# A change to a kernel

A Trainium2 kernel in raw Bass for eight cores. Each change is traced through the code before it is run; then its result is given, and at the end why.

## The inputs

From the reference program:

~~~python
D_MODEL = 2048
BATCH = 1
SEQ = 512
DEPTH = 1
D_MIX = D_MODEL
D_ATTN = D_MIX // 2
D_CONV = D_MIX - D_ATTN
ATTN_HEAD_DIM = 64
ATTN_VALUE_DIM = 2 * ATTN_HEAD_DIM
N_ATTN_HEADS = D_ATTN // ATTN_VALUE_DIM
QK_COLS = N_ATTN_HEADS * 2 * ATTN_HEAD_DIM
V_COLS = N_ATTN_HEADS * ATTN_VALUE_DIM
GLU_COLS = 2 * D_CONV
D_IN_PROJ = 2 * QK_COLS + V_COLS + GLU_COLS
CONV_WIDTH = 31
QUERY_BLOCK = 128
REL_BUCKETS = 32
REL_MAX_EXACT = REL_BUCKETS // 2
REL_MAX_DISTANCE = 128
PEER_HEADS = 8
PEER_N_KEYS = 128
PEER_N_EXPERTS = PEER_N_KEYS * PEER_N_KEYS
PEER_KEY_DIM = 256
PEER_HALF_DIM = PEER_KEY_DIM // 2
PEER_TOPK = 16
PEER_TOKEN_BLOCK = 128
LN_EPS = 1e-5
DEEPNORM_ALPHA = (2.0 * DEPTH) ** 0.25
DEEPNORM_BETA = (8.0 * DEPTH) ** -0.25
kernel_name = "hybrid_diffattn_conformer_peer_deepnorm"
_drawn_inputs = setup_inputs
def setup_inputs(seed: int = 0) -> dict:
    key = jax.random.key(seed)
    ks = jax.random.split(key, 24)
    f32 = jnp.float32
    nrm = lambda k, shape: jax.random.normal(k, shape, f32)
    L = DEPTH
    return {
        "x": nrm(ks[0], (BATCH, SEQ, D_MODEL)),
        "w_in": nrm(ks[1], (L, D_MODEL, D_IN_PROJ)) * D_MODEL ** -0.5,
        "b_glu": 0.02 * nrm(ks[2], (L, GLU_COLS)),
        "conv_w": nrm(ks[3], (L, CONV_WIDTH, D_CONV)) * CONV_WIDTH ** -0.5,
        "conv_b": 0.02 * nrm(ks[4], (L, D_CONV)),
        "conv_ln_g": 1.0 + 0.02 * nrm(ks[5], (L, D_CONV)),
        "conv_ln_b": 0.02 * nrm(ks[6], (L, D_CONV)),
        "lambda_q1": 0.1 * nrm(ks[7], (L, ATTN_HEAD_DIM)),
        "lambda_k1": 0.1 * nrm(ks[8], (L, ATTN_HEAD_DIM)),
        "lambda_q2": 0.1 * nrm(ks[9], (L, ATTN_HEAD_DIM)),
        "lambda_k2": 0.1 * nrm(ks[10], (L, ATTN_HEAD_DIM)),
        "subln_g": 1.0 + 0.02 * nrm(ks[11], (L, ATTN_VALUE_DIM)),
        "rel_bias": 0.1 * nrm(ks[12], (REL_BUCKETS, N_ATTN_HEADS)),
        "w_out": nrm(ks[13], (L, D_MIX, D_MODEL)) * (D_MIX ** -0.5) * DEEPNORM_BETA,
        "ln1_g": 1.0 + 0.02 * nrm(ks[14], (L, D_MODEL)),
        "ln1_b": 0.02 * nrm(ks[15], (L, D_MODEL)),
        "peer_wq": nrm(ks[16], (L, D_MODEL, PEER_HEADS * PEER_KEY_DIM)) * D_MODEL ** -0.5,
        "peer_keys": nrm(ks[17], (L, PEER_HEADS, 2, PEER_N_KEYS, PEER_HALF_DIM)) * PEER_HALF_DIM ** -0.5,
        "peer_u": nrm(ks[18], (L, PEER_N_EXPERTS, D_MODEL)) * D_MODEL ** -0.5,
        "peer_v": nrm(ks[19], (L, PEER_N_EXPERTS, D_MODEL)) * DEEPNORM_BETA,
        "ln2_g": 1.0 + 0.02 * nrm(ks[20], (L, D_MODEL)),
        "ln2_b": 0.02 * nrm(ks[21], (L, D_MODEL)),
    }
def setup_inputs(seed=0):
    import zlib
    import numpy as np
    out = dict(_drawn_inputs(seed))
    spreads = {}
    factors = {'b_glu': 2.91,
     'conv_ln_g': 2.832,
     'conv_ln_b': 3.117,
     'lambda_q2': 3.453,
     'lambda_k2': 5.172,
     'ln2_g': 8.247,
     'ln2_b': 7.945,
     'lambda_q1': 3.561,
     'lambda_k1': 4.627,
     'subln_g': 2.932}
    for name, (base, spread) in spreads.items():
        noise = np.random.default_rng([zlib.crc32(name.encode()), seed]).standard_normal(out[name].shape)
        drawn = base * np.exp(spread * noise) if base else spread * noise
        out[name] = __import__('jax').numpy.asarray(drawn.astype(out[name].dtype))
    for name, factor in factors.items():
        out[name] = (out[name] * factor).astype(out[name].dtype)
    return out
~~~

## The kernel

This version passes the check below. Parts that the changes do not touch are left out, as marked.

~~~python
import math
from contextlib import ExitStack
import numpy as np
import concourse.bass as bass
from concourse import mybir
from concourse.alu_op_type import AluOpType as ALU
F32 = mybir.dt.float32
F32R = mybir.dt.float32r
U32 = mybir.dt.uint32
ACT = mybir.ActivationFunctionType
AX_X = mybir.AxisListType.X
CORES = 8
P = 128
T = 512
OWN = T // CORES
D = 2048
KT = D // P
CB = 512
# ... lines 19 to 31 left out
TOPK = 16
# ... lines 33 to 37 left out
QK_COLS = HEADS * 2 * DH
V_COL0 = 2 * QK_COLS
GLU_COL0 = V_COL0 + HEADS * 2 * DH
BV = OWN - 1 + T
HALF = D // 2
LAST_CUTS = (0, CB, CB + CB // 2, HALF)
LK, UK = 4, 2
RAW_SLOTS = 6
HI_SLOTS = 6
KEY_SLOTS = 4
SLOT_BYTES = LK * 512 * 4
LATE_KEY_SLOTS = 2
ROOMS = RAW_SLOTS + KEY_SLOTS + 6 + LATE_KEY_SLOTS
BLOCK_UNITS = KT // UK
LOADS = ("KGGGGG" * 2 + "KGG" + "GQ" * 4 + "K" + "QQKQQKKK" + "O" * 5 + "XOXVVXVVXVVVVOO" + "A" * 8 + "W" * 16)
UNITS = len(LOADS) * LK // UK
def query_tile(r):
    return (0, 8, 4, 12)[r // 2] + r % 2 * UK
def value_part(n):
    return n // 2 % 2, n // 4 * 2 + n % 2
def at(kind, n):
    return 2 * [l for l, k in enumerate(LOADS) if k == kind][n // 2] + n % 2
def unit(u):
    return LOADS[u // 2], 2 * LOADS[:u // 2].count(LOADS[u // 2]) + u % 2
U_WQ = at("W", 0)
WIDE = [u for u in range(UNITS) if unit(u)[0] in "GKX"]
# ... lines 64 to 71 left out
CONV_BANK, LOGIT_BANK, TURN_BANK = 4, 6, 7
PX_BANKS = (0, 1)
PX_KEPT = 8
PV_BANK = 7
AT_BANK = 6
ACC = (5, 4, 3, 2)
X1_BANKS = (6, 7, 0, 1)
LN_BANK = 3
QP_BANKS = (0, 1)
# ... lines 81 to 89 stand in the diff
GATES_LATER = 3
FIRST_ROWS = 4
FIRST_LATE = U_WQ + 12
def bucket_ranges():
    out = [[] for _ in range(BUCKETS)]
    for n in range(T):
        b = n
        if n >= MAX_EXACT:
            b = MAX_EXACT + int(math.log(n / MAX_EXACT) / math.log(MAX_DISTANCE / MAX_EXACT) * (BUCKETS - MAX_EXACT))
            b = min(b, BUCKETS - 1)
        out[b].append(n)
    return [(o[0], o[-1]) if o else None for o in out]
def follow(kind, n):
# ... lines 103 to 109 stand in the diff
    slots = []
    for l in range(UNITS // 2):
        slots.append(min(range(ROOMS), key=lambda s: free[s]))
        free[slots[-1]] = 2 * l + 1
# ... lines 114 to 125 stand in the diff
    def __call__(self, ins):
        self.total += 1
        return ins.then_inc(self.sem, 1)
# ... lines 129 to 135 stand in the diff
    top = [BASE]
    def place(name, shape, dt, at=None):
        size = (int(np.prod(shape[1:])) * 4 + 31) // 32 * 32
        if at is None:
            at = top[0]
            top[0] += size
        assert at + size <= END, (name, at + size - END)
        return nc.alloc_sbuf_tensor_at(name, shape, dt, offset=at), at, at + size
    def fixed(name, shape, dt):
        return place(name, shape, dt)[0]
    actT, ACTT = place("actT", [P, KT, 2, T], F32R)[:2]
    RAW = place("rows", [P, RAW_SLOTS, LK, CB], F32)[1]
    hi, HI, HI_END = place("hi", [P, HI_SLOTS, UK, CB], F32R)
    kT, KT_AT, _ = place("kT", [P, HEADS, T], F32)
    pT_hi, PT, _ = place("pT_hi", [P, T // P, HEADS * OWN], F32R)
    pT_lo, _, PT_END = place("pT_lo", [P, T // P, HEADS * OWN], F32R)
    qs, MISC, _ = place("qs", [P, CB], F32)
    glu_raw = fixed("glu_raw", [CONV_T, 2, CB], F32)
# ... lines 154 to 156 left out
    x_tail, X_TAIL, MOMENTS_END = place("x_tail", [P, KT, TAIL], F32)
    MOMENTS = X_TAIL + KT * OWN * 4
    mixT = place("mixT", [P, KT, OWN], F32, X_TAIL)[0]
    ex, EX, EX_END = place("ex", [P, 2, T], F32)
    bias_t, BIAS, BIAS_END = place("bias_t", [P, 2, T], F32)
# ... lines 162 to 165 left out
    pars = fixed("pars", [P, CT * CH_PAR + HALO + 1 + T], F32)
# ... lines 167 to 169 left out
    pad_s = pars[:, CT * CH_PAR + HALO + 1:CT * CH_PAR + HALO + 1 + T]
# ... lines 171 to 176 left out
    conv_mu, e_ = place("conv_mu", [P, OWN], F32, MISC + CB * 4)[0::2]
# ... lines 178 to 187 left out
    x_rest, e_ = place("x_rest", [P, KT, REST], F32, KT_AT)[0::2]
    assert e_ <= PT_END
# ... lines 190 to 195 left out
    assert e_ <= EX_END
    PX = ACTT + (KEY_SLOTS + LATE_KEY_SLOTS) * SLOT_BYTES
    pxT = place("pxT", [P, PX_KEPT, HEADS * OWN], F32, PX)[0]
    homes = ([RAW + n * SLOT_BYTES for n in range(RAW_SLOTS)] + [ACTT + n * SLOT_BYTES for n in range(KEY_SLOTS)]
             + [MISC, KT_AT, KT_AT + SLOT_BYTES, QBLK, EX]
             + [ACTT + (KEY_SLOTS + n) * SLOT_BYTES for n in range(LATE_KEY_SLOTS)] + [PT + SLOT_BYTES])
    assert MISC + SLOT_BYTES <= PR_END and EX + SLOT_BYTES <= BIAS_END and QBLK + SLOT_BYTES <= CONV_END
    assert KT_AT + 2 * SLOT_BYTES <= PT
    raw = [place(f"raw{n}", [P, LK, CB], F32, home)[0] for n, home in enumerate(homes)]
    raw_low = [place(f"raw_low{n}", [P, LK, CB], F32R, home)[0] for n, home in enumerate(homes)]
    x1T = place("x1T", [P, KT, OWN], F32, HI)[0]
    x1 = place("x1", [P, D], F32, HI + 2 * UK * CB * 4)[0]
    gb2, e_ = place("gb2", [P, 2, HALF], F32, HI + 4 * UK * CB * 4)[0::2]
    assert e_ <= HI_END and wide_before(at("X", 2)) % HI_SLOTS == 2 and wide_before(at("X", 4)) % HI_SLOTS == 4
    keysT = place("keysT", [P, 2 * PH, NK], F32, PX + SLOT_BYTES)[0]
    gb1 = place("gb1", [P, 2, HALF], F32, PT)[0]
    junk = place("junk", [P, D], F32, PT)[0]
    assert PT + 2 * SLOT_BYTES == PT_END
# ... lines 214 to 221 left out
    assert e_ + 4 * 32 <= PX + SLOT_BYTES
    assert HI + KT * OWN * 4 == HI + UK * CB * 4
    sq_junk, e_ = place("sq_junk", [P, HEADS // 2, P], F32, HI + UK * CB * 4)[0::2]
    attn, e_ = place("attn", [P, DC // 2], F32, e_)[0::2]
    assert e_ <= HI + 2 * UK * CB * 4
    qs2 = place("qs2", [P, 2, CB], F32, HI + UK * CB * 4)[0]
# ... lines 228 to 235 left out
    pick_f, e_ = place("pick_f", [P, 2, TOPK], F32, e_)[0::2]
    ij, e_ = place("ij", [P, 2, TOPK], F32, e_)[0::2]
    name_f, e_ = place("name_f", [P, TOPK], F32, e_)[0::2]
    gate, e_ = place("gate", [P, SLOTS], F32, e_)[0::2]
    gsum, e_ = place("gsum", [P, 2], F32, e_)[0::2]
    idx, e_ = place("idx", [P, SLOTS], U32, e_)[0::2]
    dots, e_ = place("dots", [P, SLOTS], F32, e_)[0::2]
    gelu, e_ = place("gelu", [P, SLOTS], F32, e_)[0::2]
    assert e_ <= MOMENTS_END
# ... lines 245 to 250 stand in the diff
    with ctx:
# ... lines 252 to 260 stand in the diff
        unit_used = sem("unit_used")
        par_in = sem("par_in")
        consts = sem("consts")
        bv_built, bias_out = sem("bv_built"), sem("bias_out")
        bias_ok = sem("bias_ok")
        bias_in = [sem(f"bias_in{s}") for s in range(2)]
        lam_step, lam_exp = sem("lam_step"), sem("lam_exp")
        kT_ok, kT_late = sem("kT_ok"), sem("kT_late")
        glu_out, gate_sig = sem("glu_out"), sem("gate_sig")
        glu_step = sem("glu_step")
# ... lines 271 to 295 left out
        def wait_low(eng, u):
            eng.wait_ge(unit_lo, wide_before(u) + 1)
# ... lines 298 to 305 left out
        def unit_rows(u, slots):
            l, k0 = u * UK // LK, u * UK % LK
            return slots[slot_of[l]][:, k0:k0 + UK, :]
        def unit_raw(u):
            return unit_rows(u, raw)
        def unit_low(u):
            return unit_rows(u, raw_low)
        block = ctx.enter_context(nc.Block())
        @block.sync
        def _(sp):
            def source(l):
                if LOADS[l] == "X":
                    return x_loads[LOADS[:l].count("X")]
                return weights[l - LOADS[:l].count("X")]
            def load(l):
                s = slot_of[l]
                if load_before[l] is not None:
                    sp.wait_ge(unit_used, 2 * load_before[l] + 2)
                elif homes[s] == MISC:
# ... lines 325 to 349 stand in the diff
            store_half(sp, 0)
            sp.wait_ge(y_out, 6 * 16)
        @block.gpsimd
        def _(pool):
            nc.gpsimd.memset(ident[:, :], 0.0).then_inc(consts, 1)
            nc.gpsimd.memset(ones[:, :], 1.0).then_inc(consts, 1)
            nc.gpsimd.memset(pair_sum[:, :], 0.0).then_inc(consts, 1)
            nc.gpsimd.iota(iota_top[:, :], pattern=[[1, TOPK]], base=0, channel_multiplier=0,
                           allow_small_or_imprecise_dtypes=True).then_inc(consts, 1)
# ... lines 359 to 370 left out
            def last_columns():
                pool.wait_ge(gb2_in, 16)
                pool.wait_ge(y_z, 1)
                cols = slice(LAST_CUTS[2], HALF)
# ... lines 375 to 377 left out
            def gather(table, slots, arrived, j):
                s = j % len(slots)
                if j < len(slots):
                    pool.wait_ge(unit_used, 2 * max(l for l in range(UNITS // 2) if slot_of[l] == slots[s]) + 2)
                nc.gpsimd.indirect_dma_start(row_buffer(slots[s]), None, table[0],
                                             bass.IndirectOffsetOnAxis(idx[:, j:j + 1], 0)).then_inc(arrived[s], 16)
            def gather_u(j):
                if j % TOPK == 0 and j or j == 1:
                    pool.wait_ge(idx_ok, j // TOPK + 1)
                if j >= len(u_slots):
                    pool.wait_ge(dot_ok, j - len(u_slots) + 1)
                gather(peer_u, u_slots, u_in, j)
            def gather_v(j):
# ... lines 391 to 396 stand in the diff
            pool.wait_ge(idx_first, 1)
            gather_u(0)
            gather_v(0)
            for j in range(1, FIRST_ROWS):
                gather_u(j)
            u, v = FIRST_ROWS, 1
            while v < SLOTS:
                if u < SLOTS:
                    gather_u(u)
                    u += 1
                ready = u - 1 if u < SLOTS else SLOTS
                for _ in range(min(2, ready - v)):
                    gather_v(v)
                    v += 1
# ... lines 411 to 423 stand in the diff
                if n >= HI_SLOTS:
# ... lines 425 to 431 stand in the diff
                act.wait_ge(rest_in[i], 16)
                kts = slice(*PARTS[i])
                nc.scalar.activation(actT[:, kts, 0, 0:REST], x_rest[:, kts, :], ACT.Copy).then_inc(rest_hi, 1)
            def keep_keys(n, heads):
                act.wait_ge(unit_used, at("K", n) + 1)
                for h in heads:
                    nc.scalar.activation(kT[:, h, :], psum[:, K_BANKS[h % 4], :], ACT.Copy).then_inc(kT_ok, 1)
            def keep_glu(i, part):
                act.wait_ge(unit_used, at("G", (2 * i + part + 1) * BLOCK_UNITS - 1) + 1)
                if i:
                    act.wait_ge(glu_t, part + 1)
                nc.scalar.activation(glu_raw[:, part, :], psum[0:CONV_T, GLU_BANKS[2 * i + part], :], ACT.Copy).then_inc(glu_out, 1)
# ... lines 444 to 451 left out
            def keep_queries(b):
                act.wait_ge(unit_used, at("Q", b * BLOCK_UNITS + BLOCK_UNITS - 1) + 1)
                if b:
                    act.wait_ge(q_t, 1)
                nc.scalar.activation(qs[:, :], psum[:, Q_BANKS[b], :], ACT.Copy, scale=DH ** -0.5).then_inc(qs_ok, 1)
            def conv_mean():
                act.wait_ge(cl_sum, 1)
                nc.scalar.activation(conv_mu[:, :], psum[:, CONV_BANK, 0:OWN], ACT.Copy, scale=1.0 / DC).then_inc(cl_mu, 1)
# ... lines 460 to 470 left out
            def load_bias(h):
                for m in range(2):
                    act.dma_start(bias_t[m * OWN:(m + 1) * OWN, h % 2, :],
                                  bass.AP(bias_rows, h * BV, [[1, OWN], [1, T]])).then_inc(bias_in[h % 2], 16)
# ... lines 475 to 487 left out
            def keep_map(h):
                act.wait_ge(p_ps, h + 1)
                nc.scalar.activation(pT_hi[:, :, h * OWN:(h + 1) * OWN], psum[:, TURN_BANK, 0:4 * OWN].rearrange("p (k t) -> p k t", k=4),
                                     ACT.Copy).then_inc(p_hi, 1)
            def keep_px(n):
# ... lines 493 to 495 left out
                else:
                    act.wait_ge(unit_used, at("X", 2 * b + 1) + 1)
                if n >= PX_KEPT:
                    act.wait_ge(unit_used, at("V", 4 * (b - 2) + 3) + 1)
                nc.scalar.activation(pxT[:, n % PX_KEPT, :], psum[:, PX_BANKS[n % len(PX_BANKS)], :], ACT.Copy).then_inc(px_ok, 1)
            def head_squares():
                nc.scalar.activation(ms[:, 0:1], rsum[:, 0:1], ACT.Sqrt).then_inc(ms_ok, 1)
                act.wait_ge(ms_ok, 1)
                act.wait_ge(unit_used, at("V", KT - 1) + 1)
# ... lines 505 to 509 left out
            def keep_attn():
                act.wait_ge(attn_t, 1)
                nc.scalar.activation(mixT[:, 0:HEADS, :], psum[:, AT_BANK, :].rearrange("p (k t) -> p k t", k=HEADS),
                                     ACT.Copy, scale=sub_g).then_inc(mix_attn, 1)
            def load_residual():
                act.wait_ge(unit_used, at("X", 3) + 1)
                act.dma_start(x1[:, HALF:D], x_own).then_inc(own_in, 16)
            def load_last_norm():
                act.wait_ge(unit_used, at("X", 5) + 1)
                act.dma_start(gb2[:, :, :], gb_second).then_inc(gb2_in, 16)
            def load_first_norm():
                act.wait_ge(unit_used, at("X", 7) + 1)
                act.dma_start(gb1[:, :, :], gb_first).then_inc(gb1_in, 16)
            def load_sub_keys():
                act.wait_ge(unit_used, at("V", KT - 1) + 1)
# ... lines 525 to 528 left out
            def last_norm():
# ... lines 530 to 533 left out
                cols = slice(LAST_CUTS[2], HALF)
                nc.scalar.activation(y[:, cols], psum[:, ACC[1], LAST_CUTS[2] - CB:HALF - CB], ACT.Identity,
                                     scale=y_own[2][:, :], bias=y_own[3][:, :]).then_inc(y_z, 1)
            def keep_x1T(b):
                act.wait_ge(x1_t, b + 1)
                both = x1T[:, :, :].rearrange("p (h b k) t -> p b k h t", h=2, b=2)
                nc.scalar.activation(both[:, b, :, :, :], psum[:, X1_BANKS[b], :].rearrange("p (k h t) -> p k h t", k=4, h=2),
                                     ACT.Copy).then_inc(x1T_ok, 1)
            def x1_copy():
                act.wait_ge(ln_y, 2)
                act.wait_ge(x1_t, 2)
                nc.scalar.activation(x1[OWN:P, HALF:D], x1[OWN:P, 0:HALF], ACT.Copy).then_inc(x1_twin, 1)
                nc.scalar.activation(x1[0:OWN, HALF:D], x1[OWN:P, 0:HALF], ACT.Copy).then_inc(x1_twin, 1)
                act.wait_ge(x1_twin, 2)
                nc.scalar.activation(x1[OWN:P, 0:HALF], x1[0:OWN, 0:HALF], ACT.Copy).then_inc(x1_twin, 1)
            def keep_queries2(g):
                act.wait_ge(unit_used, U_WQ + (g + 1) * BLOCK_UNITS)
                nc.scalar.activation(qs2[:, g % 2, :], psum[:, ACC[g], :], ACT.Copy).then_inc(qs2_ok, 1)
# ... lines 552 to 555 left out
            def load_parameters():
                for dst, src in ((rel_t[:, :], rel_bias_t), (lam_in[:, :, :], lam_rows), (pars[:, :], par)):
                    act.dma_start(dst, src).then_inc(par_in, 16)
# ... lines 559 to 562 left out
            def then(kind, n, task, *args):
                after[at(kind, n)].append(lambda: task(*args))
            def when_used(kind, n, task, *args):
                after[follow(kind, n)].append(lambda: task(*args))
            then("G", 1, load_parameters)
            then("G", 10, store_bias)
            then("G", 11, lambda_exp)
            when_used("G", 7, keep_glu, 0, 0)
            when_used("K", 2, gate_sigmoid, 0)
            when_used("K", 3, first_biases)
            when_used("G", 15, keep_glu, 0, 1)
            then("G", 27, keep_glu, 1, 0)
# ... lines 575 to 617 left out
            for u in range(UNITS):
                window_parts(u, tail_high, rest_high)
                if u in WIDE:
                    high(u)
                for task in after.get(u, ()):
# ... lines 623 to 629 left out
                        gate_exp(g)
            nc.scalar.activation(ms[:, 1:2], ms[:, 0:1], ACT.Sqrt)
            last_norm()
            store_half(act, 1)
        @block.tensor
        def _(pe):
            def parts(u):
                return hi[:, wide_before(u) % HI_SLOTS, :, :], unit_low(u)
            def key_unit(u, r):
# ... lines 639 to 646 stand in the diff
                        for n, (wi, ai) in enumerate(PRODUCTS):
                            last = nc.tensor.matmul(psum[:, K_BANKS[c], :], w[wi][:, kk, c * P:(c + 1) * P], actT[:, kt, ai, :],
                                                    start=(kt == 0 and n == 0), stop=(kt == KT - 1 and n == 2))
                last.then_inc(unit_used, 1)
            def key_pair_unit(u, pair, r):
                w = [p.rearrange("p j (h c) -> p (j h) c", h=2) for p in parts(u)]
                for kk in range(2 * UK):
                    kt = r * 2 * UK + kk
                    for c in range(2):
                        if kt == 0:
                            pe.wait_ge(kT_ok, 2 * pair + c + 1)
                        for n, (wi, ai) in enumerate(PRODUCTS):
                            last = nc.tensor.matmul(psum[:, K_BANKS[2 * pair + c], :], w[wi][:, kk, c * P:(c + 1) * P], actT[:, kt, ai, :],
                                                    start=(kt == 0 and n == 0), stop=(kt == KT - 1 and n == 2))
                last.then_inc(unit_used, 1)
            def glu_unit(u, b, r):
# ... lines 663 to 670 stand in the diff
                        last = nc.tensor.matmul(psum[0:CONV_T, GLU_BANKS[b], :], actT[:, kt, ai, T - CONV_T:T], w[wi][:, kk, :],
                                                start=(kt == 0 and n == 0), stop=(kt == KT - 1 and n == 2))
                last.then_inc(unit_used, 1)
            def own_unit(u, kt0, bank, lhs, first, end):
                w = unit_raw(u)
                l = u * UK // LK
                pe.wait_ge(raw_in[slot_of[l]], 16 * slot_of[:l + 1].count(slot_of[l]))
                for kk in range(UK):
                    last = nc.tensor.matmul(psum[kk * OWN:(kk + 1) * OWN, bank, :], lhs(kt0 + kk), w[:, kk, :], start=first, stop=end)
# ... lines 680 to 687 stand in the diff
            def map_unit(u, b, r):
                if r % 2 == 0:
                    return
                if b == 0:
                    pe.wait_ge(p_lo, HEADS)
                for c in range(4):
                    n = 4 * b + c
                    bank = PX_BANKS[n % len(PX_BANKS)]
                    if n >= len(PX_BANKS):
                        pe.wait_ge(px_ok, n - len(PX_BANKS) + 1)
                    for kk in range(LK):
                        v = u - 1 + kk // UK
                        wide = (hi[:, wide_before(v) % HI_SLOTS, kk % UK, c * P:(c + 1) * P], unit_low(v)[:, kk % UK, c * P:(c + 1) * P])
                        for m, (wi, ai) in enumerate(PRODUCTS):
                            last = nc.tensor.matmul(psum[:, bank, :], wide[wi], (pT_hi, pT_lo)[ai][:, kk, :],
                                                    start=(kk == 0 and m == 0), stop=(kk == LK - 1 and m == 2))
                            if c == 3 and m == 2 and kk % UK == UK - 1:
# ... lines 705 to 707 left out
            def value_unit(u, b, r):
                w = unit_raw(u)
                l = u * UK // LK
# ... lines 711 to 715 left out
                pe.wait_ge(raw_in[slot_of[l]], 16 * slot_of[:l + 1].count(slot_of[l]))
                for kk in range(UK):
                    kt = r * UK + kk
                    if b == 0:
                        pe.wait_ge(px_ok, kt + 1)
                    for c in range(4):
                        h = 4 * b + c
                        last = nc.tensor.matmul(psum[c % 2 * OWN:(c % 2 + 1) * OWN, PV_BANK, h // 2 * P:(h // 2 + 1) * P],
                                                pxT[:, kt % PX_KEPT, h * OWN:(h + 1) * OWN], w[:, kk, c * P:(c + 1) * P],
                                                start=False, stop=(kt == KT - 1 and h >= HEADS - 2))
                last.then_inc(unit_used, 1)
            def rows_unit(u, part, b, r):
                w = unit_raw(u)
                l = u * UK // LK
# ... lines 730 to 734 left out
                pe.wait_ge(raw_in[slot_of[l]], 16 * slot_of[:l + 1].count(slot_of[l]))
# ... lines 736 to 739 left out
            def wq_unit(u, i, r):
                if i == 0:
                    pe.wait_ge(x1T_ok, r // 4 + 1)
                own_unit(u, query_tile(r), ACC[i], lambda kt: x1T[:, kt, :], r == 0, r == BLOCK_UNITS - 1)
# ... lines 744 to 771 left out
            def turn_maps(h):
# ... lines 773 to 777 left out
                for k in range(T // P):
# ... lines 779 to 817 left out
            def then(kind, n, task, *args):
                after[at(kind, n)].append(lambda: task(*args))
            then("K", 2, glu_transposes, 0, 0)
            then("G", 19, glu_transposes, 0, 1)
            then("G", 27, glu_transposes, 1, 0)
# ... lines 823 to 856 left out
            for u in range(UNITS):
                if u == 0:
                    pe.wait_ge(first_lo, 1)
                elif u in WIDE:
                    wait_low(pe, u)
                kind, n = unit(u)
                if kind == "G":
                    glu_unit(u, n // BLOCK_UNITS, n % BLOCK_UNITS)
                elif kind == "K" and n < BLOCK_UNITS:
                    key_unit(u, n)
                elif kind == "K":
                    key_pair_unit(u, (n - BLOCK_UNITS) // 4, n % 4)
                elif kind == "Q":
                    query_unit(u, n // BLOCK_UNITS, n % BLOCK_UNITS)
                elif kind == "X":
                    map_unit(u, n // 2, n)
                elif kind == "V":
                    value_unit(u, *value_part(n))
                elif kind == "W":
                    wq_unit(u, n // BLOCK_UNITS, n % BLOCK_UNITS)
                else:
                    rows_unit(u, "OA".index(kind), n // CT, n % CT)
# ... lines 879 to 881 left out
            def add_rows(j):
                pe.wait_ge(spread_ok, j + 1)
                pe.wait_ge(v_in[j % len(v_slots)], 16 * (j // len(v_slots) + 1))
                for b in range(2):
                    for h in range(2):
                        last = nc.tensor.matmul(psum[h * OWN:(h + 1) * OWN, ACC[b], :], spread[:, j % SPREADS, :],
                                                row_buffer(v_slots[j % len(v_slots)])[:, (2 * h + b) * CB:(2 * h + b + 1) * CB],
# ... lines 889 to 901 left out
            for b in range(2):
                for h in range(2):
                    nc.tensor.matmul(psum[h * OWN:(h + 1) * OWN, ACC[b], :], alpha_id[:, 0:OWN],
                                     x1[0:OWN, (2 * h + b) * CB:(2 * h + b + 1) * CB], start=True, stop=False)
            for j in range(SLOTS):
                add_rows(j)
                if j == SLOTS - 3:
                    keep_clock(10, QP_BANKS[0])
# ... lines 910 to 923 stand in the diff
                                        ALU.subtract).then_inc(unit_lo, 1)
            def tail_low(i):
                dve.wait_ge(tail_hi, i + 1)
                kts = slice(*PARTS[i])
                nc.vector.tensor_tensor(actT[:, kts, 1, REST:T], x_tail[:, kts, :], actT[:, kts, 0, REST:T].bitcast(F32),
                                        ALU.subtract).then_inc(tail_lo, 1)
            def rest_low(i):
                dve.wait_ge(rest_hi, i + 1)
                kts = slice(*PARTS[i])
                nc.vector.tensor_tensor(actT[:, kts, 1, 0:REST], x_rest[:, kts, :], actT[:, kts, 0, 0:REST].bitcast(F32),
                                        ALU.subtract).then_inc(rest_lo, 1)
            def bias_by_distance():
                dve.wait_ge(par_in, PARAMS)
                nc.vector.memset(bv[:, 0:OWN - 1], MASKED)
                nc.vector.tensor_copy(bv[:, OWN - 1:OWN - 1 + MAX_EXACT], rel_t[:, 0:MAX_EXACT])
                for b, span in enumerate(bucket_ranges()):
                    if b >= MAX_EXACT and span:
                        n = span[1] - span[0] + 1
                        last = nc.vector.tensor_copy(bv[:, OWN - 1 + span[0]:OWN - 1 + span[0] + n],
                                                     bass.AP(rel_t, b, [[BUCKETS, HEADS], [0, n]]))
# ... lines 944 to 949 left out
            def map_signs():
                dve.wait_ge(lam_exp, 1)
                nc.vector.tensor_tensor(neg_lam[:, :], lam_s[:, 1:2], lam_s[:, 0:1], ALU.subtract).then_inc(lam_step, 1)
# ... lines 953 to 958 left out
            def glu_value(i):
                half = slice(4 * i, 4 * i + 4)
# ... lines 961 to 969 left out
            def conv_taps(i, t0, t1):
                half = slice(4 * i, 4 * i + 4)
# ... lines 972 to 989 left out
            def query_blocks(b):
# ... lines 991 to 993 left out
                for m in range(2):
                    rows = slice(m * DH, (m + 1) * DH)
# ... lines 996 to 999 left out
            def sum_tiles(src):
                return nc.vector.reduce_sum(conv_s[:, 0 if src is conv_y else 1, :], src[:, :, :].rearrange("p c t -> p t c"), AX_X)
# ... lines 1002 to 1007 left out
            def conv_centre():
                dve.wait_ge(cl_mu, 1)
                nc.vector.tensor_tensor(conv_y[:, :, :], conv_y[:, :, :], over_channels(conv_mu), ALU.subtract).then_inc(cl_sub, 1)
# ... lines 1011 to 1015 left out
            def softmax_start(h):
# ... lines 1017 to 1020 left out
                row = bass.AP(bias_t, h % 2 * T + T - 1, [[2 * T, P], [-1, T]])
# ... lines 1022 to 1031 left out
            def map_low(h):
                dve.wait_ge(p_hi, h + 1)
                heads = slice(h * OWN, (h + 1) * OWN)
                nc.vector.tensor_tensor(pT_lo[:, :, heads], psum[:, TURN_BANK, 0:4 * OWN].rearrange("p (k t) -> p k t", k=4),
                                        pT_hi[:, :, heads].bitcast(F32), ALU.subtract).then_inc(p_lo, 1)
            def keep_late_keys():
                dve.wait_ge(unit_used, at("K", 15) + 1)
# ... lines 1039 to 1051 left out
            def add_mix(b):
                cols = x1[:, b * CB:(b + 1) * CB]
                dve.wait_ge(unit_used, at("A", CT * b + CT - 1) + 1)
                dve.wait_ge(own_in, 16)
                nc.vector.scalar_tensor_tensor(cols, x1[:, HALF + b * CB:HALF + (b + 1) * CB], ALPHA, psum[:, ACC[b], :],
# ... lines 1057 to 1059 left out
            def first_norm():
# ... lines 1061 to 1066 left out
                step(nc.vector.tensor_tensor(ln_dev[:, :], ln_mv[:, 0:1], mean, ALU.subtract))
# ... lines 1068 to 1073 left out
                for b in range(2):
                    cols = slice(b * CB, (b + 1) * CB)
                    step.wait(b)
                    step(nc.vector.scalar_tensor_tensor(x1[:, cols], x1[:, cols], ln_mean[:, :], gb1[:, 0, cols], ALU.subtract, ALU.mult))
# ... lines 1078 to 1107 left out
            def route_head(g):
# ... lines 1109 to 1113 left out
                first = bass.AP(top_v, 0, [[2 * TOPK, P], [1, TOPK], [0, TOPK]])
                second = bass.AP(top_v, TOPK, [[2 * TOPK, P], [0, TOPK], [1, TOPK]])
                route(nc.vector.tensor_tensor(cand[:, 0, :].rearrange("p (a b) -> p a b", a=TOPK), first, second, ALU.add))
# ... lines 1117 to 1140 left out
                s = slice(g * TOPK, (g + 1) * TOPK)
                known = 1 if g == 0 else 0
                nc.vector.tensor_copy(idx[:, g * TOPK + known:(g + 1) * TOPK], name_f[:, known:]).then_inc(idx_ok, 1)
                nc.vector.tensor_tensor(gate[:, s], best_v[:, 0, :], bass.AP(best_v, 0, [[TOPK, P], [0, TOPK]]),
                                        ALU.subtract).then_inc(diff_ok, 1)
# ... lines 1146 to 1153 left out
            def dot(j):
# ... lines 1155 to 1158 left out
                nc.vector.scalar_tensor_tensor(junk[:, :], row_buffer(u_slots[s]), 1.0, x1[:, :], ALU.mult, ALU.mult,
# ... lines 1160 to 1168 left out
            def then(kind, n, task, *args):
                after[at(kind, n)].append(lambda: task(*args))
            def when_used(kind, n, task, *args):
                after[follow(kind, n)].append(lambda: task(*args))
            then("G", 6, bias_by_distance)
            then("G", 7, lambda_sums)
            then("G", 13, map_signs)
            then("G", 23, glu_value, 0)
            then("G", 25, conv_taps, 0, 0, 4)
            then("G", 27, conv_taps, 0, 4, 8)
            then("G", 29, conv_taps, 0, 8, 12)
            then("G", 31, conv_taps, 0, 12, 14)
# ... lines 1181 to 1227 left out
            for u in range(FIRST_LATE):
                window_parts(u, tail_low, rest_low)
# ... lines 1230 to 1265 left out
            last(nc.vector.tensor_tensor(y_own[0][:, :], y_mv[:, 0:1], mean, ALU.subtract))
# ... lines 1267 to 1274 left out
            for n in range(2):
                cols = slice(LAST_CUTS[n], LAST_CUTS[n + 1])
                if n == 1:
                    dve.wait_ge(y_z, 1)
                last(nc.vector.scalar_tensor_tensor(y[:, cols], psum[:, ACC[n], 0:LAST_CUTS[n + 1] - LAST_CUTS[n]], y_mv[:, 0:1], gb2[:, 0, cols],
                                                    ALU.subtract, ALU.mult))
                last.wait()
                nc.vector.scalar_tensor_tensor(y[:, cols], y[:, cols], y_own[2][:, :], gb2[:, 1, cols], ALU.mult, ALU.add).then_inc(y_cols, 1)
def in_slot_order(rows):
    return rows.reshape(-1, P, rows.shape[1]).transpose(1, 0, 2).reshape(P, LK * CB)
def weight_loads(w_in, w_out, wq):
    loads = []
    for l, kind in enumerate(LOADS):
        n = 2 * LOADS[:l].count(kind)
        b, r = divmod(n, BLOCK_UNITS)
        w, col = w_in, 0
        if kind == "X":
            continue
        if kind == "G":
            b, col = (2, 0, 3, 1)[b], GLU_COL0
        elif kind == "K" and n < BLOCK_UNITS:
            col = QK_COLS
        elif kind == "K":
            row, col = n % 4 * LK * P, QK_COLS + CB + (n - BLOCK_UNITS) // 4 * CB // 2
            loads.append(in_slot_order(w[row:row + 2 * LK * P, col:col + CB // 2]))
            continue
        elif kind == "V":
            (b, r), col = value_part(n), V_COL0
        elif kind in "OA":
            b, r = divmod(n, CT)
            tiles = [w_out[(kt + (CT if kind == "O" else 0)) * P:][:P, h * HALF + b * CB:][:, :CB] for kt in (r, r + 1) for h in range(2)]
            loads.append(in_slot_order(np.concatenate(tiles)))
            continue
        row, col = r * UK * P, col + b * CB
        if kind == "W":
            w, row = wq, query_tile(r) * P
        loads.append(in_slot_order(w[row:row + LK * P, col:col + CB]))
    return np.stack(loads)
def kernel(x, w_in, b_glu, conv_w, conv_b, conv_ln_g, conv_ln_b, lambda_q1, lambda_k1, lambda_q2, lambda_k2, subln_g,
# ... lines 1314 to 1316 left out
    x = np.asarray(x)[0]
    def twice_by_halves(g, b):
        both = np.stack([np.asarray(g)[0], np.asarray(b)[0]]).reshape(2, 2, HALF)
        return np.repeat(both.transpose(1, 0, 2), OWN, axis=0)
    channels = np.concatenate([np.asarray(conv_w)[0], np.asarray(conv_b), np.asarray(conv_ln_g), np.asarray(conv_ln_b),
                               np.asarray(b_glu)[0].reshape(2, DC)]).reshape(CH_PAR, CT, P).transpose(2, 1, 0).reshape(P, CT * CH_PAR)
    by_pairs = np.asarray(peer_wq).reshape(D, 2, PH // 2, CB // 2).transpose(0, 2, 1, 3).reshape(D, D)
    shared = {
        "weights": weight_loads(np.asarray(w_in)[0], np.asarray(w_out)[0], by_pairs), "peer_u": peer_u, "peer_v": peer_v,
        "lam_rows": np.broadcast_to(np.concatenate([np.asarray(a) for a in (lambda_q1, lambda_k1, lambda_q2, lambda_k2)]), (P, 4, DH)),
        "gb_first": twice_by_halves(ln1_g, ln1_b), "gb_second": twice_by_halves(ln2_g, ln2_b),
        "rel_bias_t": np.asarray(rel_bias).T,
# ... lines 1329 to 1334 stand in the diff
        window = np.zeros((T, D), np.float32)
        window[first:] = x[:(c + 1) * OWN]
        turned = window.T.reshape(KT, P, T).transpose(1, 0, 2)
        pad_row = np.zeros(T, np.float32)
        pad_row[T - first:] = MASKED
        valid = np.zeros(T, np.float32)
        valid[first:] = 1.0
# ... lines 1342 to 1348 stand in the diff
    args = {n: nc.dram_tensor(n, a.shape, F32, kind="ExternalInput").ap() for n, a in in_maps[0].items()}
    out = nc.dram_tensor("out", (OWN, D), F32, kind="ExternalOutput").ap()
    layer(nc, out=out, **args)
    result = run_bass_kernel_spmd(nc, in_maps, core_ids=list(range(CORES)))
    return np.concatenate([result.results[c]["out"] for c in range(CORES)])[None]
~~~

## The check

Each version is built for the chip and then run in the instruction-level simulator with its race detector on. The run must end, and the outputs must be finite and agree with the reference within bounds. A version can fail by a data race, a semaphore race, a deadlock, NaN or inf, wrong values, a read of memory that it has not written, or a refusal by the build. The simulator fills memory that was never written with NaN and refuses most reads of bytes that still belong to an earlier tile.

## Change 1, to the kernel above

~~~diff
--- before.py
+++ after.py
@@ -81,9 +81,12 @@
 SC_BANKS = (6, 7)
 TAIL = 96
 REST = T - TAIL
-PARTS = ((0, 2), (2, 4), (4, 8), (8, 12), (12, 16))
+STAGED = 2 * UK
+PARTS = ((4, 16), (4, 8), (8, 12), (12, 16))
 LAST_REST = ("G", 20)
-PART_AT = {("K", 0): 0, ("K", 1): 1, ("G", 2): 2, ("G", 4): 3, ("G", 6): 4, ("K", 2): 2, ("K", 4): 3, ("K", 6): 4}
+TAIL_AT = ("G", 0)
+REST_AT = {("K", 2): 1, ("K", 4): 2, ("K", 6): 3}
+FIRST_SLOT, STAGE_SLOTS = 1, (0, 2)
 SLOTS = 4 * TOPK
 SPREADS = 8
 ROUTE_AFTER = {1: 8, 2: 14, 3: 22}
@@ -103,7 +106,7 @@
     v = at(kind, n)
     w = wide_before(v) + HI_SLOTS
     return WIDE[w] if w < len(WIDE) else max(v, WIDE[-1])
-FREE_AT = ([-1] * RAW_SLOTS + [at("K", 12 + n // 2) for n in range(KEY_SLOTS)]
+FREE_AT = ([-1, -3, -1] + [-2] * (RAW_SLOTS - 3) + [at("K", 12 + n // 2) for n in range(KEY_SLOTS)]
            + [at("O", 0)] + [at("O", 3)] * 3 + [at("O", 7)] + [at("K", 14)] * LATE_KEY_SLOTS + [at("X", 7)])
 def load_slots():
     free = list(FREE_AT)
@@ -114,12 +117,10 @@
     before = [max((k for k in range(l) if slots[k] == slots[l]), default=None) for l in range(len(slots))]
     return slots, before
 def window_parts(u, tail, rest):
-    kind, n = unit(u)
-    i = PART_AT.get((kind, n))
-    if i is not None and (kind == "G" or n < 2):
-        tail(i)
-    if i is not None and kind == "K":
-        rest(i)
+    if unit(u) == TAIL_AT:
+        tail(0)
+    if unit(u) in REST_AT:
+        rest(REST_AT[unit(u)])
 class Steps:
     def __init__(self, eng, sem):
         self.eng, self.sem, self.total = eng, sem, 0
@@ -129,7 +130,7 @@
     def wait(self, behind=0):
         if self.total > behind:
             self.eng.wait_ge(self.sem, self.total - behind)
-def layer(nc, x_tailT, x_restT, x_loads, x_own, par, lam_rows, weights, rel_bias_t,
+def layer(nc, first_rows, x_tailT, x_restT, x_loads, x_own, par, lam_rows, weights, rel_bias_t,
           gb_first, keys_t, peer_u, peer_v, gb_second, out):
     bias_rows = nc.dram_tensor("bias_rows", [HEADS, BV], F32, kind="Internal")
     BASE, END = 16512, 229344
@@ -245,6 +246,14 @@
     slot_of, load_before = load_slots()
     ring = sorted(range(ROOMS), key=lambda s: max(l for l in range(UNITS // 2) if slot_of[l] == s))
     u_slots, v_slots = ring[0:1] + ring[2:5], ring[1:2] + ring[5:]
+    assert slot_of[0] == FIRST_SLOT and tuple(slot_of[4:6]) == STAGE_SLOTS
+    stages = [place(f"stage{n}", [P, D], F32, RAW + FIRST_SLOT * SLOT_BYTES + (2 * n - 1) * UK * CB * 4)[0] for n in range(2)]
+    def stage_x(kt):
+        n = kt // UK
+        col = ((n + n + kt % UK) * CB) if n else kt * CB
+        return stages[n][:, col:col + CB]
+    def stage_w(n):
+        return stages[n][:, (1 - n) * UK * CB:(2 - n) * UK * CB].rearrange("p (j c) -> p j c", j=UK)
     def row_buffer(s):
         return raw[s][:, :, :].rearrange("p j c -> p (j c)")
     ctx = ExitStack()
@@ -252,9 +261,11 @@
         psum = ctx.enter_context(nc.psum_tensor("psum", [P, 8, CB], F32))
         def sem(name):
             return ctx.enter_context(nc.semaphore(name))
-        tail_in, rest_in = ([sem(f"{n}_in{i}") for i in range(len(PARTS))] for n in ("tail", "rest"))
+        tail_in, rest_in = sem("tail_in"), [sem(f"rest_in{i}") for i in range(len(PARTS))]
+        stage_in = [sem(f"stage_in{n}") for n in range(2)]
+        stage_hi, stage_lo, stage_own = sem("stage_hi"), sem("stage_lo"), sem("stage_own")
         tail_hi, tail_lo, rest_hi, rest_lo = sem("tail_hi"), sem("tail_lo"), sem("rest_hi"), sem("rest_lo")
-        first_in, first_hi, first_lo = [sem(f"first_in{n}") for n in range(UK)], sem("first_hi"), sem("first_lo")
+        first_hi, first_lo = sem("first_hi"), sem("first_lo")
         raw_in = [sem(f"raw_in{s}") for s in range(ROOMS)]
         unit_hi = sem("unit_hi")
         unit_lo = sem("unit_lo")
@@ -325,25 +336,24 @@
                     sp.wait_ge(cl_mul, 1)
                 elif homes[s] == EX:
                     sp.wait_ge(p_ps, HEADS)
+                elif s in STAGE_SLOTS:
+                    sp.wait_ge(stage_lo, 2 + UK * STAGE_SLOTS.index(s))
+                    sp.wait_ge(stage_own, STAGE_SLOTS.index(s) + 1)
                 elif s >= RAW_SLOTS:
                     sp.wait_ge(unit_used, FREE_AT[s] + 1)
                 sp.dma_start(row_buffer(s), source(l)).then_inc(raw_in[s], 16)
-            def load_x(i, dst, src, arrived):
+            def load_tail(i):
                 k0, k1 = PARTS[i]
-                sp.dma_start(dst[:, k0:k1, :], src[:, k0:k1, :]).then_inc(arrived[i], 16)
+                sp.dma_start(x_tail[:, k0:k1, :], x_tailT[:, k0:k1, :]).then_inc(tail_in, 16)
             def load_rest(i):
-                if i < len(PARTS) - 1:
-                    load_x(i, x_rest, x_restT, rest_in)
+                k0, k1 = PARTS[i]
+                sp.dma_start(x_rest[:, k0:k1, :], x_restT[:, k0:k1, :]).then_inc(rest_in[i], 16)
             def load_window(u):
-                window_parts(u, lambda i: load_x(i, x_tail, x_tailT, tail_in), load_rest)
+                window_parts(u, load_tail, lambda i: None if i == len(PARTS) - 1 else load_rest(i))
                 if unit(u) == LAST_REST:
-                    load_x(len(PARTS) - 1, x_rest, x_restT, rest_in)
-            load_window(0)
-            for n in range(UK):
-                tile = slice(n * CB, (n + 1) * CB)
-                sp.dma_start(row_buffer(slot_of[0])[:, tile], source(0)[:, tile]).then_inc(first_in[n], 16)
-            load_window(1)
-            sp.dma_start(row_buffer(slot_of[0])[:, UK * CB:], source(0)[:, UK * CB:]).then_inc(raw_in[slot_of[0]], 16)
+                    load_rest(len(PARTS) - 1)
+            for n in range(2):
+                sp.dma_start(stages[n][:, :], first_rows[n]).then_inc(stage_in[n], 16)
             for l in range(1, UNITS // 2):
                 load_window(2 * l)
                 load(l)
@@ -391,6 +401,13 @@
                 if j >= len(v_slots):
                     pool.wait_ge(v_used, j - len(v_slots) + 1)
                 gather(peer_v, v_slots, v_in, j)
+            def stage_own_rows(n):
+                pool.wait_ge(stage_in[n], 16)
+                for kt in range(n * UK, (n + 1) * UK):
+                    last = nc.gpsimd.tensor_copy(x_tail[:, kt, TAIL - OWN:TAIL], stage_x(kt)[:, T - OWN:T])
+                last.then_inc(stage_own, 1)
+            stage_own_rows(0)
+            stage_own_rows(1)
             pool.wait_ge(par_in, PARAMS)
             for h in range(HEADS):
                 mask_bias(h)
@@ -411,13 +428,22 @@
             last_columns()
         @block.scalar
         def _(act):
+            def stage_high(kts):
+                for kt in kts:
+                    nc.scalar.activation(actT[:, kt, 0, :], stage_x(kt), ACT.Copy).then_inc(stage_hi, 1)
             def high(u):
                 l = u * UK // LK
                 if u == 0:
-                    act.wait_ge(first_in[0], 16)
-                    nc.scalar.activation(hi[:, 0, 0, :], unit_raw(0)[:, 0, :], ACT.Copy).then_inc(first_hi, 1)
-                    act.wait_ge(first_in[1], 16)
-                    nc.scalar.activation(hi[:, 0, 1, :], unit_raw(0)[:, 1, :], ACT.Copy).then_inc(unit_hi, 1)
+                    act.wait_ge(stage_in[0], 16)
+                    stage_high([0])
+                    nc.scalar.activation(hi[:, 0, 0, :], stage_w(0)[:, 0, :], ACT.Copy).then_inc(first_hi, 1)
+                    stage_high([1])
+                    nc.scalar.activation(hi[:, 0, 1, :], stage_w(0)[:, 1, :], ACT.Copy).then_inc(unit_hi, 1)
+                    return
+                if u == 1:
+                    act.wait_ge(stage_in[1], 16)
+                    stage_high([2, 3])
+                    nc.scalar.activation(hi[:, 1, :, :], stage_w(1), ACT.Copy).then_inc(unit_hi, 1)
                     return
                 act.wait_ge(raw_in[slot_of[l]], 16 * slot_of[:l + 1].count(slot_of[l]))
                 n = wide_before(u)
@@ -425,7 +451,7 @@
                     act.wait_ge(unit_used, WIDE[n - HI_SLOTS] + 1)
                 nc.scalar.activation(hi[:, n % HI_SLOTS, :, :], unit_raw(u), ACT.Copy).then_inc(unit_hi, 1)
             def tail_high(i):
-                act.wait_ge(tail_in[i], 16)
+                act.wait_ge(tail_in, 16)
                 kts = slice(*PARTS[i])
                 nc.scalar.activation(actT[:, kts, 0, REST:T], x_tail[:, kts, :], ACT.Copy).then_inc(tail_hi, 1)
             def rest_high(i):
@@ -639,8 +665,11 @@
                 w = parts(u)
                 for kk in range(UK):
                     kt = r * UK + kk
-                    if kk == 0 and ("K", r) in PART_AT:
-                        pe.wait_ge(rest_lo, PART_AT["K", r] + 1)
+                    if kt < STAGED:
+                        pe.wait_ge(stage_lo, kt + 1)
+                    elif kk == 0 and ("K", r) in REST_AT:
+                        pe.wait_ge(rest_lo, REST_AT["K", r])
+                        pe.wait_ge(tail_lo, 1)
                     if u == 0 and kk:
                         wait_low(pe, 0)
                     for c in range(4):
@@ -663,8 +692,8 @@
                 w = parts(u)
                 for kk in range(UK):
                     kt = r * UK + kk
-                    if kk == 0 and ("G", r) in PART_AT and b == 0:
-                        pe.wait_ge(tail_lo, PART_AT["G", r] + 1)
+                    if kt == STAGED:
+                        pe.wait_ge(tail_lo, 1)
                     if b >= 2 and kt == 0:
                         pe.wait_ge(glu_out, b - 1)
                     for n, (wi, ai) in enumerate(PRODUCTS):
@@ -680,8 +709,8 @@
                 last.then_inc(unit_used, 1)
             def query_unit(u, b, r):
                 if b == 0 and r == 0:
-                    for i in range(len(PARTS)):
-                        pe.wait_ge(tail_in[i], 16)
+                    pe.wait_ge(tail_in, 16)
+                    pe.wait_ge(stage_own, 2)
                 if r == 0:
                     pe.wait_ge(glu_out, 3 + b)
                 own_unit(u, r * UK, Q_BANKS[b], lambda kt: x_tail[:, kt, TAIL - OWN:TAIL], r == 0, r == BLOCK_UNITS - 1)
@@ -910,14 +939,25 @@
             join_halves()
         @block.vector
         def _(dve):
+            def stage_low(kts):
+                for kt in kts:
+                    dve.wait_ge(stage_hi, kt + 1)
+                    nc.vector.tensor_tensor(actT[:, kt, 1, :], stage_x(kt), actT[:, kt, 0, :].bitcast(F32), ALU.subtract).then_inc(stage_lo, 1)
             def low(u):
                 if u == 0:
+                    stage_low([0])
                     dve.wait_ge(first_hi, 1)
-                    nc.vector.tensor_tensor(unit_low(0)[:, 0, :], unit_raw(0)[:, 0, :], hi[:, 0, 0, :].bitcast(F32),
+                    nc.vector.tensor_tensor(unit_low(0)[:, 0, :], stage_w(0)[:, 0, :], hi[:, 0, 0, :].bitcast(F32),
                                             ALU.subtract).then_inc(first_lo, 1)
+                    stage_low([1])
                     dve.wait_ge(unit_hi, 1)
-                    nc.vector.tensor_tensor(unit_low(0)[:, 1, :], unit_raw(0)[:, 1, :], hi[:, 0, 1, :].bitcast(F32),
+                    nc.vector.tensor_tensor(unit_low(0)[:, 1, :], stage_w(0)[:, 1, :], hi[:, 0, 1, :].bitcast(F32),
                                             ALU.subtract).then_inc(unit_lo, 1)
+                    return
+                if u == 1:
+                    stage_low([2, 3])
+                    dve.wait_ge(unit_hi, 2)
+                    nc.vector.tensor_tensor(unit_low(1), stage_w(1), hi[:, 1, :, :].bitcast(F32), ALU.subtract).then_inc(unit_lo, 1)
                     return
                 dve.wait_ge(unit_hi, wide_before(u) + 1)
                 nc.vector.tensor_tensor(unit_low(u), unit_raw(u), hi[:, wide_before(u) % HI_SLOTS, :, :].bitcast(F32),
@@ -1329,6 +1369,7 @@
         "keys_t": np.asarray(peer_keys)[0].reshape(2 * PH, NK, P).transpose(2, 0, 1),
     }
     shared = {n: np.ascontiguousarray(np.asarray(a)) for n, a in shared.items()}
+    k_first = shared["weights"][0]
     in_maps = []
     for c in range(CORES):
         first = T - (c + 1) * OWN
@@ -1342,7 +1383,9 @@
         halo_row = valid[T - CONV_T:T - OWN]
         par = np.concatenate([channels, np.broadcast_to(halo_row, (P, HALO)), np.asarray(subln_g)[0][:, None],
                               np.broadcast_to(pad_row, (P, T))], axis=1)
-        own = {"x_tailT": turned[:, :, REST:], "x_restT": turned[:, :, :REST], "x_loads": np.stack([in_slot_order(window[:, n * CB:(n + 1) * CB]) for n in range(D // CB)]),
+        first = [np.concatenate([turned[:, kt, :] for kt in range(2)] + [k_first[:, 0:UK * CB]], axis=1),
+                 np.concatenate([k_first[:, UK * CB:]] + [turned[:, kt, :] for kt in range(2, STAGED)], axis=1)]
+        own = {"first_rows": np.stack(first), "x_tailT": turned[:, :, REST:], "x_restT": turned[:, :, :REST], "x_loads": np.stack([in_slot_order(window[:, n * CB:(n + 1) * CB]) for n in range(D // CB)]),
                "x_own": x[c * OWN:(c + 1) * OWN].reshape(OWN, 2, HALF).transpose(1, 0, 2).reshape(P, HALF), "par": par}
         in_maps.append({**shared, **{n: np.ascontiguousarray(a) for n, a in own.items()}})
     nc = bacc.Bacc("TRN2", target_bir_lowering=False, num_devices=1)
~~~

### Trace

1. Hunks in order.
- Constants: `PARTS` becomes four entries; `TAIL_AT`, `REST_AT`, `STAGED = 4`, `FIRST_SLOT, STAGE_SLOTS = 1, (0, 2)` are new; `PART_AT` goes.
- `FREE_AT`: the first six entries become -1, -3, -1, -2, -2, -2.
- `window_parts`: one tail part, three rest parts.
- `layer` gains `first_rows`.
- `stages`, `stage_x`, `stage_w` lie over raw slots 0 to 2.
- Semaphores: `tail_in` is single, `stage_in`, `stage_hi`, `stage_lo`, `stage_own` are new, `first_in` goes.
- SP: the split first load goes, two stage loads come, slots 0 and 2 get waits.
- Pool: `stage_own_rows` copies into `x_tail`.
- ACT: `high(0)` and `high(1)` read the stages.
- PE: waits of `key_unit`, `glu_unit`, `query_unit`.
- DVE: `stage_low` and `low(0)`, `low(1)`.
- Host: `k_first` and `first_rows`.

2. Slot assignment. `load_slots` takes the smallest `free`. Load 0 takes slot 1 (-3), after which `free[1] = 1`. Loads 1, 2, 3 take slots 3, 4, 5 (-2). Loads 4 and 5 take 0 and 2 (-1). `free` is now 9, 1, 11, 3, 5, 7, and the other rooms hold `at("K", 12)` = 60 or more. Load 6 therefore takes slot 1. The assertion `slot_of[0] == FIRST_SLOT and tuple(slot_of[4:6]) == STAGE_SLOTS` holds.

3. Stage bytes. `SLOT_BYTES` is 8192 and `UK * CB * 4` is 4096. Stage 0 is RAW+4096 to RAW+12288: the upper half of slot 0 and the lower half of slot 1. Stage 1 is RAW+12288 to RAW+20480: the upper half of slot 1 and the lower half of slot 2. `stage_w(0)` is columns 1024:2048, slot 1's first two rows, the same bytes as `unit_low(0)`. `stage_w(1)` is columns 0:1024, slot 1's last two rows. `stage_x` gives columns 0 and 512 for kt 0, 1, and 1024 and 1536 for kt 2, 3. The host's concatenations have that order: x then weights, weights then x, 2048 columns each.

4. Do loads 4 and 5 overwrite live x rows? Load 4 waits for `stage_lo` 2 and `stage_own` 1, load 5 for 4 and 2. Each `stage_low` waited on its `stage_hi`, so ACT's read is covered too, and Pool's read is covered by `last.then_inc(stage_own, 1)`, since the Trainium skill's PSUM page calls the GpSimd queue strict FIFO and both copies keep each core on its own partitions. These are the writes that could race, and they are ordered.

5. Start-up order, checked for a cycle. ACT: x0, w row 0, x1, w row 1. DVE: x0 after `stage_hi` 1, w row 0 after `first_hi`, x1 after `stage_hi` 2, w row 1 after `unit_hi` 1. PE at u = 0 waits `first_lo`, then `stage_lo` 1 and 2. At u = 1, kt 2 and 3 wait for `stage_lo` 3 and 4. No engine waits on something later than itself.

6. Tail. `TAIL_AT` is u = 2, reached by SP's `load_window(2)`. One DMA fills kt 4 to 15, and ACT's `tail_high(0)` raises `tail_hi` to 1. `tail_low(0)` waits `tail_hi` `i + 1` = 1. PE's G units wait for `tail_lo` 1 at kt 4; kt 0 to 3 are covered since PE itself waited `stage_lo` 4 at u = 1. Own columns of kt 0 to 3 come from Pool, and `query_unit` waits `stage_own` 2. Pool and the DMA write disjoint kts.

7. Rest. K loads stand at 0, 6, 12, 23, so K2 is u = 12, K4 is 24, K6 is 46. SP issues parts 1 and 2 in `load_window(12)` and `(24)`, part 3 at G 20, u = 26. ACT's `rest_high(1)` waits `rest_in[1]` and ends with `.then_inc(rest_hi, 1)`, giving `rest_hi` = 1 at u = 12, 2 at u = 24, 3 at u = 46. PE waits `rest_lo` for `REST_AT["K", r]`, 1, 2 and 3, which matches three increments.

8. Does DVE use the same numbering? `rest_low` is not in the diff and still has `dve.wait_ge(rest_hi, i + 1)`. At u = 12 it is `rest_low(1)` and waits for 2, whereas `rest_hi` is 1. The second increment comes from ACT at u = 24. Before that ACT runs `high(23)`, wide number 23, which waits `unit_used` for `WIDE[17] + 1` = 18. PE cannot pass u = 12 without `rest_lo` 1, which DVE makes only after this wait. That closes a cycle. Even if it did not, `rest_low(3)` would wait for 4 where the printed calls give three increments in all.

9. Does ACT itself get past u = 12? `high(12)` has l = 6, slot 1, and waits `raw_in[1]` for `16 * slot_of[:7].count(1)` = 32. The removed line `.then_inc(raw_in[slot_of[0]], 16)` was the first 16. The new first rows increment `stage_in` instead, and SP's loop is `range(1, UNITS // 2)`, so load 0 never touches `raw_in[1]`. Load 6 brings it to 16. The next load into slot 1 would have to raise it, but its `sp.wait_ge(unit_used, 2 * load_before[l] + 2)` asks for 14, so units 12 and 13 must be used first. ACT stops here by a second, separate cycle.

10. Is the reload itself reachable? Load 6 waits `unit_used` 2 and PE finishes u = 0 and 1 from step 5, so it lands; then nothing raises `raw_in[1]` further.

11. Remaining places. In the host, `first` is rebound to a list after `window`, `pad_row` and `valid` have used it, and the next core resets it. `first_rows` reaches `layer` through `**args`. Pool's `tensor_copy` has SBUF operands only, which is legal. DVE's stage subtraction has both inputs starting at partition 0, so the different-quadrant case does not arise.

12. Weighing. No race or bad read appears on the way to u = 12, and the early units have all their data. At u = 12 two fixed counts are short on every schedule: `raw_in[1]` is 16 against 32, and `rest_hi` is 1 against 2. ACT, DVE, PE and SP should then wait on each other for ever. The forecast is a deadlock at the third K unit.

Verdict before the run: it deadlocks (chance of passing: 2 in 100).

### Result

The version deadlocked.

~~~text
DeadlockException: Deadlock detected!
simulate(): machine quiescent with 22 timeline(s) still parked — deadlock:
  core 0 I-1562: parked on SemWait { wait: SyncWait { sync_type: semaphore, id: 135, ant_name: Some("unit_lo"), wait_mode: sem_ge_imm, wait_value: Some(13), wait_reg: None }, receive_overhead_ns: 12 }
  core 0 I-200: parked on SemWait { wait: SyncWait { sync_type: semaphore, id: 136, ant_name: Some("unit_used"), wait_mode: sem_ge_imm, wait_value: Some(14), wait_reg: None }, receive_overhead_ns: 0 }
  core 0 I-3380: parked on SemWait { wait: SyncWait { sync_type: semaphore, id: 112, ant_name: Some("rest_hi"), wait_mode: sem_ge_imm, wait_value: Some(2), wait_reg: None }, receive_overhead_ns: 7 }
  core 0 I-362: parked on SemWait { wait: SyncWait { sync_type: semaphore, id: 142, ant_name: Some("bias_in0"), wait_mode: sem_ge_imm, wait_value: Some(32), wait_reg: None }, receive_overhead_ns: 35 }
[cut]
~~~

## Trying a fix

Steps 8 and 9 found both faults: `rest_low(1)` is parked on `rest_hi` 2, `high(12)` lacks 16 on `raw_in[1]`, and SP's `unit_used` 14 and PE's `unit_lo` 13 follow. The printed message is cut before any `raw_in` line; a repair must put both counts right.

~~~diff
--- before.py
+++ after.py
@@ -263,9 +263,10 @@
             return ctx.enter_context(nc.semaphore(name))
         tail_in, rest_in = sem("tail_in"), [sem(f"rest_in{i}") for i in range(len(PARTS))]
-        stage_in = [sem(f"stage_in{n}") for n in range(2)]
+        stage_in = [sem("stage_in0")]
         stage_hi, stage_lo, stage_own = sem("stage_hi"), sem("stage_lo"), sem("stage_own")
         tail_hi, tail_lo, rest_hi, rest_lo = sem("tail_hi"), sem("tail_lo"), sem("rest_hi"), sem("rest_lo")
         first_hi, first_lo = sem("first_hi"), sem("first_lo")
         raw_in = [sem(f"raw_in{s}") for s in range(ROOMS)]
+        stage_in.append(raw_in[FIRST_SLOT])
         unit_hi = sem("unit_hi")
         unit_lo = sem("unit_lo")
@@ -969,5 +970,5 @@
                                         ALU.subtract).then_inc(tail_lo, 1)
             def rest_low(i):
-                dve.wait_ge(rest_hi, i + 1)
+                dve.wait_ge(rest_hi, i)
                 kts = slice(*PARTS[i])
                 nc.vector.tensor_tensor(actT[:, kts, 1, 0:REST], x_rest[:, kts, :], actT[:, kts, 0, 0:REST].bitcast(F32),
~~~

The second stage load now gives `raw_in[1]` its first 16, so load 6 makes 32, and `rest_low` waits for 1, 2, 3. The new risk is the shared semaphore. SP issues load 6 after `stage_own` 2 and `unit_used` 2, hence after both waits for 16, so its increments are ordered. A second fault past u = 12, hidden in left-out users of `x_rest` or the slots, remains possible; the printed counts otherwise agree. Chance of passing: 84 in 100.

The patched version passed the check.

The run confirms that the two corrected counts together let the version end with right values; neither hunk was run alone, and the patched version was not run on a chip. It cures the fault and gives up no overlap or part of the change. "SP's `unit_used` 14" is likely, as the message names no engine. By the printed counts, lowering each slot 1 `raw_in` wait by 16 should also serve, but at several places; it was not run.

## Why change 1 failed

The rule comes from the code: a wait must not ask for more than its increments can supply. In the passing kernel five parts counted from 0, and load 0 incremented its slot's semaphore, so a count taken from the index or from the slot's history was always met.

A chip would hang too: the hang-debugging page of the Trainium skill names unsatisfiable semaphore waits as a cause.

The trace in hindsight. The forecast was right. Steps 8 and 9 decided it, and both hold: the message prints the wait of step 8, and the fault of step 9 is real by recount, though no wait on `raw_in` is among the printed lines. The patched version has neither fault.

Step 8's block at `high(23)` holds, though with `raw_in` alone cured ACT would already stop at `high(18)`, which needs `unit_used` 13 (not run). The parked `unit_lo` 13 fits units 0 to 11 having got through, as steps 5 and 6 held. The later units ran only in the patched version. The definition of `wide_before` and DVE's calls of `low` stand in left-out lines; that parked wait fits the trace's reading of both.

To carry over. When a change drops the first parts of a numbered series or reroutes a slot's first load to another semaphore, recount every wait still computed from the index or slot history against the increments that remain, on the engines the diff leaves untouched too.
